# A change to a kernel

A Trainium2 kernel in Tile. Each change is traced through the code before it is run; then its result is given, and at the end why.

## The inputs

From the reference program:

~~~python
D_MODEL = 1024
BATCH = 1
SEQ = 1024
DEPTH = 1
DEC_BATCH = 1
DEC_SEQ = 1024
PAST_LEN = 128
N_META = 16
GRID_W = 64
HEAD_DIM = 64
N_Q_HEADS = 8
N_KV_HEADS = 2
ATTN_WIDTH = N_Q_HEADS * HEAD_DIM
KV_WIDTH = N_KV_HEADS * HEAD_DIM
LRU_WIDTH = D_MODEL - ATTN_WIDTH
LRU_BLOCKS = 8
LRU_BLOCK_W = LRU_WIDTH // LRU_BLOCKS
IN_WIDTH = ATTN_WIDTH + 2 * KV_WIDTH + 2 * LRU_WIDTH
CONV_W = 4
CONV_LEFT = 2
LRU_C = 8.0
ROPE_AXIS_DIM = HEAD_DIM // 2
ROPE_THETA = 10000.0
Q_BLOCK = 128
FFN_HIDDEN = -(-8 * D_MODEL // (3 * 256)) * 256
EPS = 1e-6
kernel_name = "hymba_griffin_axial_gqa_encoder"
_drawn_inputs = setup_inputs
def setup_inputs(seed: int = 0) -> dict:
    key = jax.random.key(seed)
    ks = jax.random.split(key, 24)
    f32 = jnp.float32
    nrm = lambda k, shape, scale: scale * jax.random.normal(k, shape, f32)
    gain = lambda k, shape: 1.0 + 0.02 * jax.random.normal(k, shape, f32)
    u = jax.random.uniform(ks[14], (DEPTH, 2, LRU_WIDTH), f32, minval=0.9, maxval=0.999)
    s = u ** (1.0 / LRU_C)
    lru_lam = jnp.log(s) - jnp.log1p(-s)
    return {
        "x_prompt": jax.random.normal(ks[0], (BATCH, SEQ, D_MODEL), f32),
        "x_sample": jax.random.normal(ks[1], (DEC_BATCH, DEC_SEQ, D_MODEL), f32),
        "meta_tokens": nrm(ks[2], (N_META, D_MODEL), 1.0),
        "norm_mix_g": gain(ks[3], (DEPTH, D_MODEL)),
        "w_in": nrm(ks[4], (DEPTH, D_MODEL, IN_WIDTH), D_MODEL ** -0.5),
        "q_norm_g": gain(ks[5], (DEPTH, HEAD_DIM)),
        "k_norm_g": gain(ks[6], (DEPTH, HEAD_DIM)),
        "conv_w": nrm(ks[7], (DEPTH, CONV_W, LRU_WIDTH), CONV_W ** -0.5),
        "conv_b": nrm(ks[8], (DEPTH, LRU_WIDTH), 0.01),
        "lru_w_a": nrm(ks[9], (DEPTH, 2, LRU_BLOCKS, LRU_BLOCK_W, LRU_BLOCK_W), LRU_BLOCK_W ** -0.5),
        "lru_b_a": nrm(ks[10], (DEPTH, 2, LRU_WIDTH), 0.01),
        "lru_w_x": nrm(ks[11], (DEPTH, 2, LRU_BLOCKS, LRU_BLOCK_W, LRU_BLOCK_W), LRU_BLOCK_W ** -0.5),
        "lru_b_x": nrm(ks[12], (DEPTH, 2, LRU_WIDTH), 0.01),
        "lru_lam": lru_lam,
        "attn_out_g": gain(ks[15], (DEPTH, ATTN_WIDTH)),
        "lru_out_g": gain(ks[16], (DEPTH, LRU_WIDTH)),
        "w_out": nrm(ks[17], (DEPTH, D_MODEL, D_MODEL), D_MODEL ** -0.5),
        "norm_ffn_g": gain(ks[18], (DEPTH, D_MODEL)),
        "w_gate_up": nrm(ks[19], (DEPTH, D_MODEL, 2 * FFN_HIDDEN), D_MODEL ** -0.5),
        "w_down": nrm(ks[20], (DEPTH, FFN_HIDDEN, D_MODEL), FFN_HIDDEN ** -0.5),
        "final_norm_g": gain(ks[21], (D_MODEL,)),
    }
def setup_inputs(seed=0):
    import zlib
    import numpy as np
    out = dict(_drawn_inputs(seed))
    spreads = {}
    factors = {'q_norm_g': 4.66,
     'k_norm_g': 4.675,
     'lru_b_a': 21.95,
     'lru_b_x': 8.0,
     'attn_out_g': 14.993,
     'lru_out_g': 15.025,
     'norm_ffn_g': 5.18,
     'final_norm_g': 7.489}
    for name, (base, spread) in spreads.items():
        noise = np.random.default_rng([zlib.crc32(name.encode()), seed]).standard_normal(out[name].shape)
        drawn = base * np.exp(spread * noise) if base else spread * noise
        out[name] = __import__('jax').numpy.asarray(drawn.astype(out[name].dtype))
    for name, factor in factors.items():
        out[name] = (out[name] * factor).astype(out[name].dtype)
    return out
~~~

## The kernel

This version passes the check below. Parts that the changes do not touch are left out, as marked.

~~~python
from contextlib import ExitStack
import concourse.bass as bass
import concourse.tile as tile
from concourse import mybir
from concourse._compat import with_exitstack
from concourse.masks import make_identity
F32 = mybir.dt.float32
F32R = mybir.dt.float32r
AF = mybir.ActivationFunctionType
ALU = mybir.AluOpType
AX = mybir.AxisListType
PSUM = bass.MemoryType.PSUM
P = 128
D = 1024
KD = D // P
NT = 1024
TT = NT // P
NM = 16
L = NT + NM
# ... lines 20 to 22 left out
LW = 512
CT = LW // P
# ... lines 25 to 34 left out
def cols(ap):
    n = 1
    for d in ap.shape[1:]:
        n *= d
    return n
class Engine:
# ... lines 41 to 48 left out
    def __init__(self, eng, kind, plan):
        self.eng, self.kind, self.plan, self.free, self.sqrt = eng, kind, plan, 0.0, False
        self.cold, self.win, self.busy = True, 0, 0.0
# ... lines 52 to 59 left out
    def __getattr__(self, op):
        fn = getattr(self.eng, op)
        def emit(*args, **kw):
            plan = self.plan
# ... lines 64 to 68 left out
            ins = [a for a in aps if not any(a is o for o in aps[:1])]
# ... lines 70 to 101 left out
class Plan:
    LEAD = 0.3
    def __init__(self):
        self.now = self.end = self.dma = 0.0
        self.depth = 0
        self.tasks = []
        self.tiles = {}
        self.slots = {}
        self.last = {}
        self.bufs = {"rope_sm": 1, "_sm_": 4, "_ps_g_": 5, "_ps_d_": 3}
    @staticmethod
    def key(ap):
        dims = list(ap.ap)
        lo = ap.offset % dims[0][0] if dims[0][0] else ap.offset
        hi = lo + 1
# ... lines 117 to 155 left out
    def done(self, ins, outs, end):
# ... lines 157 to 174 left out
    def spawn(self, g, wait=0.0):
        self.tasks.append([self.now + wait, g])
        return g
    def tick(self, us=0.0):
        self.now += us
        for e in list(self.tasks):
            if e[0] <= self.now + 1e-6:
                end, self.end = self.end, 0.0
                self.depth += 1
                try:
                    wait = next(e[1])
                    e[0] = max(self.now + 0.05, self.end - self.LEAD) if wait is None else self.now + wait
                except StopIteration:
                    self.tasks.remove(e)
                self.depth -= 1
                self.end = max(self.end, end)
    def live(self, *gs):
        return any(e[1] is g for e in self.tasks for g in gs)
    def wait_for(self, cond):
        while not cond():
            self.now = max(self.now, min(e[0] for e in self.tasks))
            self.tick()
    def finish(self, *gs):
        self.wait_for(lambda: not self.live(*gs))
# ... lines 199 to 202 left out
def hymba_kernel(ctx, tc, ins, outs, dbg=None):
    nc = tc.nc
    plan = Plan()
# ... lines 206 to 208 left out
    spawn, tick, live, wait_for, finish, drain = (
        plan.spawn, plan.tick, plan.live, plan.wait_for, plan.finish, plan.drain)
    sb = ctx.enter_context(tc.tile_pool(name="sb", bufs=1))
    ctx.enter_context(tc.manual_schedule())
    def slot(tag, shape, dt=F32, name=None):
        return sb.tile(shape, dt, tag=tag, name=name or tag)
    def fv(ap):
        return ap.bitcast(F32)
    def dump(name, ap):
        if dbg is not None and name in dbg:
# ... lines 219 to 226 left out
    sm = ctx.enter_context(tc.tile_pool(name="sm", bufs=4))
# ... lines 228 to 230 left out
    meta_lru = sb.tile([P, CT, NM], F32, name="meta_lru")
# ... lines 232 to 244 left out
    def setup_rope(T_, arena):
        T_.rope_k = False
        arena2 = slot(S_Z[2], [P, 1024], name="setup2")
        gq_b = arena[:, 0:HD]
        sync.dma_start(out=gq_b, in_=bcast_rows(ins["q_norm_g"][0]))
        sync.dma_start(out=gk_b, in_=bcast_rows(ins["k_norm_g"][0]))
        rc = arena2[:, 0:512].rearrange("p (t d) -> p t d", d=HD)
        rs = arena2[:, 512:1024].rearrange("p (t d) -> p t d", d=HD)
        sync.dma_start(out=rc, in_=ins["rope"][0].rearrange("(t p) d -> p t d", p=P))
        sync.dma_start(out=rs, in_=ins["rope"][1].rearrange("(t p) d -> p t d", p=P))
        yield 8.0
        for nm, g, scale in (("k", gk_b, 1.0), ("q", gq_b, 0.125)):
            T_.rope_k = nm == "q"
            if nm == "q":
                yield 30.0
            gs = arena[:, 128:192] if nm == "q" else arena[:, 192:256]
            pool.tensor_scalar(gs, g, scale, None, ALU.mult)
            pool.tensor_tensor(ropeC[nm], rc, gs[:, None, :].to_broadcast([P, TT, HD]), ALU.mult)
            yield
            gv = gs.rearrange("p (a b c) -> p a b c", a=2, b=2)
            for a in range(2):
                for b in range(2):
                    c0 = a * 32 + b * 16
                    pool.tensor_tensor(
                        ropeS[nm][:, :, c0:c0 + 16],
                        rs[:, :, c0:c0 + 16],
                        gv[:, a, 1 - b, :][:, None, :].to_broadcast([P, TT, 16]),
                        ALU.mult,
                    )
                yield
    def setup_lru(arena):
# ... lines 276 to 307 left out
    def rstd(src_ss, n, width, cols=1):
# ... lines 309 to 313 left out
    class WStream:
        def __init__(self, items, lo_eng, hi_dve=False):
            self.hi_dve = hi_dve
            self.items = items
            self.n_load = 0
            self.n_split = 0
            self.raw = {}
            self.out = {}
            self.lo_eng = lo_eng
        def load(self):
            i = self.n_load
            if i >= len(self.items):
                return
            self.n_load += 1
            raw = slot(f"wr{i % 2}", [P, 4, 256], name="wraw")
            for dst, src in self.items[i]:
                sync.dma_start(out=raw[:, :, dst], in_=src)
            self.raw[i] = raw
        def split(self, hi=None, lo=None):
            i = self.n_split
            if i >= len(self.items):
                return
            self.n_split += 1
            raw = self.raw.pop(i)
            hi = slot(f"wh{i % 2}", [P, 4, 256], F32R, name="whi") if hi is None else hi
            lo = slot(f"wl{i % 2}", [P, 4, 256], F32R, name="wlo") if lo is None else lo
            if self.hi_dve and 4 <= i < 10:
                dve.tensor_copy(hi, raw)
            else:
                act.copy(hi, raw)
            self.lo_eng(i).tensor_tensor(lo, raw, fv(hi), ALU.subtract)
            self.out[i] = (hi, lo)
        def prime(self, n_split=1):
            self.load()
            self.load()
            for _ in range(n_split):
                self.split()
        def take(self, i, ahead=True):
            if ahead:
                while self.n_split < min(i + 2, len(self.items)):
                    self.split()
                    self.load()
            return self.out.pop(i)
    def wcols(w, kh, c0, n):
        return w[kh * 512:(kh + 1) * 512, c0:c0 + n].rearrange("(k p) c -> p k c", p=P)
    def mm3(out, lh, ll, rh, rl, first, last):
        pe.matmul(out, lhsT=lh, rhs=rh, start=first, stop=False)
        pe.matmul(out, lhsT=lh, rhs=rl, start=False, stop=False)
        pe.matmul(out, lhsT=ll, rhs=rh, start=False, stop=last)
    def chain(*gs):
        for g in gs:
            yield from g
    S_Q = [f"s{i}" for i in range(4)]
    S_Z = [f"s{i}" for i in range(4, 8)]
    S_K, S_C, S_CH, S_CL, S_XIN, S_GW, S_GR = (f"s{i}" for i in range(10, 17))
    w_in = ins["w_in"][0]
    w_out = ins["w_out"][0]
    def norm_task(src, dst, g_b, n):
        ss = sm.tile([P, 1], F32, tag="ss", name="ss")
        act.activation(dst[:n], src[:n], AF.Square, accum_out=ss[:n])
        yield
        r = rstd(ss[:n], n, D)
        yield
        dve.scalar_tensor_tensor(dst[:n], src[:n], r[:n], g_b[:n], ALU.mult, ALU.mult)
    def trans_half(mk, xn, xs, c0, n, hf):
        tp = mk([P, 4, P], "tp")
        for i in range(4):
            k = hf * 4 + i
            pe.transpose(tp[:, i, :n], xn[:n, k * P:(k + 1) * P], idf[:n, :n])
        hi, lo = xs[hf][:, :, c0:c0 + n], xs[2 + hf][:, :, c0:c0 + n]
        act.copy(hi, tp[:, :, :n])
        dve.tensor_tensor(lo, tp[:, :, :n], fv(hi), ALU.subtract)
    class Trunk:
# ... lines 387 to 403 stand in the diff
        T.xt = {}
        T.xn = {}
    def xs_alloc(T, hf):
        for i, tag in enumerate((T.xa, T.xb)[hf]):
            T.xs[hf + 2 * i] = slot(tag, [P, 4, L], F32R, name="xs" + tag)
    XT_TAGS, XN_TAGS = [S_CH, S_CL] + S_Q[0:2], [S_XIN, S_GW] + S_Q[2:4]
    def xload(T, t):
        T.xt[t] = slot(XT_TAGS[t % 4], [P, D], name="xt")
        sync.dma_start(out=T.xt[t], in_=T.x[t * P:(t + 1) * P, :])
    def xnorm(T, t):
        T.xn[t] = slot(XN_TAGS[t % 4], [P, D], name="xn")
        yield from norm_task(T.xt.pop(t), T.xn[t], T.g, P)
        if t + 4 < TT:
            xload(T, t + 4)
    def xload_all(T, ts):
        for t in ts:
            if t in (4, 5):
                if t == 4:
                    T.xv = slot("V", [P, 2, D], name="xv")
                T.xn[t] = T.xv[:, t - 4]
            else:
                T.xn[t] = slot((S_CH, S_CL, "s2", "s3", None, None, S_XIN, S_GW)[t], [P, D], name="xn")
            sync.dma_start(out=T.xn[t], in_=T.x[t * P:(t + 1) * P, :])
    def xnorm_all(T, ts, mk):
        for t in ts:
            ss = sm.tile([P, 2], F32, tag="ssf", name="ssx")
            for hf in range(2):
                act.activation(mk([P, 512], "jk"), T.xn[t][:, hf * 512:hf * 512 + 512], AF.Square,
                               accum_out=ss[:, hf:hf + 1])
            yield
            pool.tensor_tensor(ss[:, 0:1], ss[:, 0:1], ss[:, 1:2], ALU.add)
            r = rstd(ss[:, 0:1], P, D)
            yield
            dve.scalar_tensor_tensor(T.xn[t], T.xn[t], r, T.g, ALU.mult, ALU.mult)
            yield
            T.xdone.add(t)
    def xtrans_all(T, hf, ts, mk, gap):
        for t in ts:
            while t not in T.xdone:
                yield
            trans_half(mk, T.xn[t], T.xs, NM + t * P, P, hf)
            yield gap
    def p1(T, b):
        T.st = ExitStack()
        ps = T.ps = T.st.enter_context(tc.tile_pool(name="ps", bufs=1, space=PSUM))
        st = ExitStack()
        ps_a = st.enter_context(tc.tile_pool(name="ps_a", bufs=1, space=PSUM))
# ... lines 451 to 459 stand in the diff
            return xs[k // 4][:, k % 4], xs[2 + k // 4][:, k % 4]
        ktok = slot(S_K, [P, TT, P], name="ktok")
        vst = slot("V", [P, TT, NKV, P], F32R, name="vst")
        qtok = []
        def norm_rope(ps, dst, C, S, nt, H, tmp, prev, done):
            n = nt * H * HD
            while live(*prev):
                yield
            xnn, sq = tmp(n)
            act.activation(sq.rearrange("p (t d) -> p t d", t=nt), ps, AF.Square)
            yield
            ss = sm.tile([P, nt * H], F32, tag=f"ssh{nt * H}", name="ssh")
# ... lines 472 to 474 left out
            r = rstd(ss, P, HD, nt * H)
            yield
            for t in range(nt):
                dve.tensor_tensor(
                    xnn[:, t * H * HD:(t + 1) * H * HD].rearrange("p (h d) -> p h d", d=HD),
                    ps[:, t, :].rearrange("p (h d) -> p h d", d=HD),
                    r[:, t * H:(t + 1) * H][:, :, None].to_broadcast([P, H, HD]), ALU.mult)
            done.append(1)
            while b == 0 and not T.rope_k:
                yield
            def swapped(eng, bb):
                for t in range(nt):
                    sl = slice(t * H * HD, (t + 1) * H * HD)
# ... lines 488 to 502 left out
        r_tasks, r_done, live_c = [], {}, {}
# ... lines 504 to 516 left out
        def q_ropes():
# ... lines 518 to 522 left out
            for qc, t in ((1, 0), (0, 2), (1, 2), (0, 4), (1, 4), (0, 6), (1, 6)):
                while (qc, t) not in r_done:
                    yield
                yield from q_rope(qc, t, rope_tmp(lambda: sm.tile([P, D], F32, tag="rope", name="ropet", bufs=1)))
                yield ROPE_GAP
        def kv_post(ps, t, nt, tmp, prev):
            vs = ps[:, :, 128:256].rearrange("p t (v d) -> p t v d", v=NKV)
            act.copy(vst[:, t:t + nt, :, 0:HD], vs)
            yield
            dve.tensor_tensor(vst[:, t:t + nt, :, HD:P], vs, fv(vst[:, t:t + nt, :, 0:HD]), ALU.subtract)
            yield from norm_rope(ps[:, :, 0:128], ktok[:, t:t + nt, :], ropeC["k"][:, t:t + nt, :],
                                 ropeS["k"][:, t:t + nt, :], nt, NKV, tmp, prev,
                                 r_done.setdefault(t, []))
        def kv_meta_post(kp):
            vs = kp[:, 128:256].rearrange("p (v d) -> p v d", v=NKV)
            act.copy(vmeta[:, :, 0:HD], vs)
            yield
            dve.tensor_tensor(vmeta[:, :, HD:P], vs, fv(vmeta[:, :, 0:HD]), ALU.subtract)
            tmp = slot(S_Q[3], [P, 512], name="ropem")[:NM, 0:256]
            act.copy(tmp[:, 128:256], kp[:, 0:128])
            act.activation(tmp[:, 0:128], tmp[:, 128:256], AF.Square)
            yield
            ss = sm.tile([P, NKV], F32, tag="ssh2", name="ssh")
            dve.tensor_reduce(ss[:NM], tmp[:, 0:128].rearrange("p (h d) -> p h d", d=HD), AX.X, ALU.add)
            yield
            r = rstd(ss[:NM], NM, HD, NKV)
            yield
            for v in range(NKV):
                dve.scalar_tensor_tensor(
                    kmeta[:, v * HD:(v + 1) * HD], tmp[:, 128 + v * HD:128 + (v + 1) * HD],
                    r[:NM, v:v + 1], gk_b[:NM], ALU.mult, ALU.mult)
        def conv_done(ct):
            wait_for(lambda: ct in live_c)
            finish(live_c[ct])
        def tok_half(ps, c0, n, wh, wl, hf, first, last):
            for k in range(4):
                xh, xl = xk(hf * 4 + k)
                mm3(ps, xh[:, c0:c0 + n], xl[:, c0:c0 + n], wh[:, k, :], wl[:, k, :],
                    first and k == 0, last and k == 3)
        def q_mm(qc, wbase, order, ready):
            banks = []
            for kh in range(2):
                wh, wl = ws.take(wbase + kh)
                for t in range(TT):
                    i = t // 2
                    if kh == 0 and t % 2 == 0:
                        ready(order[i])
                        banks.append(bank(order[i], [P, 2, 256], "qp"))
                    tok_half(banks[i][:, t % 2, :], NM + t * P, P, wh, wl, kh,
                             kh == 0 and t % 2 == 0, kh == 1 and t % 2 == 1)
                    if t % 2 == 1 and kh == 1:
                        if not qtok:
                            wait_for(lambda: CT - 1 in live_g)
                            qtok.extend(slot(S_Q[i], [P, 2, 512], name=f"qtok{i}") for i in range(4))
# ... lines 577 to 650 stand in the diff
            more = slot("s2", [P, 2, 512], name="ltr")
            B_["ltr"] = [arena[:, 3 * NB_ + 512 * i:3 * NB_ + 512 * (i + 1)] for i in range(3)] + [more[:, 0], more[:, 1]]
            gwr = B_["gwr"] = slot(S_GR, [P, 4, P], name="gwr")
            pool.memset(gwr, 0.0)
            B_["ch"] = slot(S_CH, [P, L], F32R, name="ch")
            B_["cl"] = slot(S_CL, [P, L], F32R, name="cl")
            B_["gwt"] = slot(S_GW, [P, 2, 4, P], F32R, name="gwt")
            gw_load(0)
        def gw_load(ct):
            for e in range(2):
                for i, nm in enumerate(("lru_w_a", "lru_w_x")):
                    sync.dma_start(
                        out=B_["gwr"][e * 64:(e + 1) * 64, 2 * i:2 * i + 2, e * 64:(e + 1) * 64],
                        in_=ins[nm][0, :, 2 * ct + e].rearrange("d i j -> i d j"))
        def gate_task(ct, d, c0, c1):
            arena, la, lv, lw, ltr, ch, cl, gwt = (B_[k] for k in ("arena", "la", "lv", "lw", "ltr", "ch", "cl", "gwt"))
            n = c1 - c0
            o = c0 if d == 0 else NT + c0
            if n == NM:
                tr = arena[:, 8192 - NM:]
            else:
                tr = ltr[cnt[0] % (5 if ct < CT - 1 else 3)]
# ... lines 673 to 678 stand in the diff
                act.activation(dst, gp[:, :n], AF.Tanh, scale=0.5, bias=hb[:, d, ct:ct + 1])
            yield
            act.activation(a, tr, AF.Exp, scale=c2[:, d, ct:ct + 1], bias=c2[:, d, ct:ct + 1])
            act.activation(tr, tr, AF.Tanh, scale=c2n[:, d, ct:ct + 1], bias=c2n[:, d, ct:ct + 1])
            dve.scalar_tensor_tensor(v, v, 1.0, css[ct % 2][:, c0:c1], ALU.add, ALU.mult)
            yield
            pool.tensor_tensor(w_, a, a, ALU.mult)
            yield
            dve.scalar_tensor_tensor(w_, w_, 1.0, tr, ALU.add, ALU.mult)
        def conv_task(ct):
            xin, cs = xins[ct % 2], css[ct % 2]
            dve.tensor_scalar(cs, xin[:, 0:L], convw[:, ct, 0:1], convb[:, ct:ct + 1], ALU.mult, ALU.add)
            dve.scalar_tensor_tensor(cs, xin[:, 1:1 + L], convw[:, ct, 1:2], cs, ALU.mult, ALU.add)
            yield
            dve.scalar_tensor_tensor(cs, xin[:, 2:2 + L], convw[:, ct, 2:3], cs, ALU.mult, ALU.add)
            dve.scalar_tensor_tensor(cs, xin[:, 3:3 + L], convw[:, ct, 3:4], cs, ALU.mult, ALU.add)
            yield
        sf, sr = slice(0, L), slice(L, NB_)
        live_f, live_r, live_g, live_z = {}, {}, {}, {}
        def lru_task(ct):
# ... lines 699 to 708 stand in the diff
            la, lv, lw, ch, cl, gwt, gwr = (B_[k] for k in ("la", "lv", "lw", "ch", "cl", "gwt", "gwr"))
# ... lines 710 to 716 stand in the diff
            dve.tensor_tensor(cl, cs, fv(ch), ALU.subtract)
            yield
            live_g[ct] = []
            for i, (d, c0, c1) in enumerate([(0, 0, NM), (0, NM, NM + 512), (0, NM + 512, L),
                                             (1, NM + 512, L), (1, NM, NM + 512)]):
                if ct and i == 0:
                    while ct - 1 not in live_f or live(live_f[ct - 1]):
                        yield
                if ct and i == 3:
                    while ct - 1 not in live_r or live(live_r[ct - 1]):
                        yield
                while ct == CT - 1 and i > 3 and live(live_g[ct][i - 3]):
                    yield
                live_g[ct].append(spawn(gate_task(ct, d, c0, c1)))
                if i:
# ... lines 732 to 741 stand in the diff
                mul.tensor_tensor(lv[:, sf], lv[:, sf], lw[:, sf], ALU.mult)
                yield
                dve.tensor_tensor_scan(lv[:, 0:NM], la[:, 0:NM], lv[:, 0:NM], 0.0, ALU.mult, ALU.add)
                yield
                dve.tensor_tensor_scan(rec, la[:, NM:L], lv[:, NM:L], lv[:, NM - 1:NM], ALU.mult, ALU.add)
            def rev():
                yield
                mul.tensor_tensor(lv[:, sr], lv[:, sr], lw[:, sr], ALU.mult)
# ... lines 750 to 753 left out
                (pool if ct < CT - 1 else dve).tensor_tensor(rec, rec, lv[:, sr], ALU.add)
            live_f[ct] = spawn(fwd())
            live_r[ct] = spawn(rev())
            yield
            while live(live_f[ct], live_r[ct], *live_z[ct]):
                yield
            yield
            dve.scalar_tensor_tensor(z[ct], z[ct], 0.25, rec, ALU.mult, ALU.mult)
        def gelu_task(ct, o, r0):
            t = z[ct][:, r0:r0 + 512]
            act.activation(t, o, AF.Square, scale=GELU_A ** 0.5)
            yield
            dve.scalar_tensor_tensor(t, t, 1.0, o, ALU.add, ALU.mult)
            yield
            act.activation(t, t, AF.Tanh, scale=GELU_S)
# ... lines 769 to 808 stand in the diff
            zw = T.zw = [slot(t, [P, CT, NT], F32R, name="zw") for t in T.xa]
            zs = T.zs = slot("wl0", [P, NT], name="zs")
            zq = slot("wh0", [P, NT], name="zq")
            for ct in range(CT):
                while live(lru_tasks[ct]):
                    yield
                act.mul(zw[0][:, ct], z[ct], g_lru[:, ct:ct + 1])
                act.activation(zs if ct == 0 else zq, z[ct], AF.Square)
                yield
                dve.scalar_tensor_tensor(zw[1][:, ct], z[ct], g_lru[:, ct:ct + 1], fv(zw[0][:, ct]),
                                         ALU.mult, ALU.subtract)
                if ct:
                    dve.tensor_tensor(zs, zs, zq, ALU.add)
                T.n_z = ct + 1
                yield
        def h_task():
            while live(T.k_task, *lru_tasks):
                yield
            T.h = slot("H", [P, TT, D], name="h")
# ... lines 828 to 834 stand in the diff
            tps = []
            for c0 in (0, 512, 1024):
                tp = bank(f"a{c0 // 512}", [P, 512], "ktp")
                tps.append(tp)
                if c0 < NT:
                    for i in range(4):
                        pe.transpose(tp[:, i * P:(i + 1) * P], ktok[:, c0 // P + i, :], idf)
                else:
                    pe.transpose(tp[:, :NM], kmeta, idf[:NM, :NM])
            yield
            parts = []
            for i, tp in enumerate(tps):
                cc = slice(i * 512, min(i * 512 + 512, L))
                n = cc.stop - cc.start
                for v in range(NKV):
                    same = slice(v * HD, (v + 1) * HD)
                    act.copy(kh_[v][same, cc], tp[same, :n])
                    parts.append((v, same, slice((1 - v) * HD, (2 - v) * HD), cc, tp[same, :n]))
            for v, same, other, cc, src in parts:
# ... lines 854 to 869 stand in the diff
            pass
        T.q1 = q_mm(1, 12, ("d1", "t0", "t1", "d0"), ready)
        for kh, t in T.q1:
            if t == 0:
                T.k_task = spawn(k_prep())
                spawn(h_task())
            if t == TT - 1:
                break
        T.z_task = spawn(z_task())
        finish(T.k_task)
        st.close()
        T.r_done = r_done
        T.vst, T.qtok = vst, qtok
    def attention(T, b):
        vst, qtok, kh_, kl_ = T.vst, T.qtok, T.kh, T.kl
        bank, bank_t = T.bank, T.bank_t
        T.tset = (0, 1)
        S = T.st.enter_context(tc.tile_pool(name="ps_s", bufs=1, space=PSUM)).tile([P, 3, 512], F32, name="S")
        dve.memset(S[:, 2, 346:348], NEG)
        def out_block(aw, wt, t, c0, n, r, tmp=None):
            op = bank("d1", [P, 512], "op")[:, :n]
            cs_ = slice(c0, c0 + n)
            for ct in range(CT):
                a_h, a_l = aw(ct)
                w_h, w_l = wt(ct)
                mm3(op, a_h, a_l, w_h, w_l, ct == 0, ct == CT - 1)
                if ct < CT - 1 and (n == 512 or ct == 1):
                    yield
            if tmp is None:
                dve.scalar_tensor_tensor(T.h[:, t, cs_], op, r, T.h[:, t, cs_], ALU.mult, ALU.add)
            else:
                act.mul(tmp[:, c0 // 512], op, r)
# ... lines 902 to 908 left out
        def wl_split(ck, raw):
            hi = slot(("wh1", "s7")[ck % 2], [P, CT, 256], F32R, name="wLh")
            lo = slot(("wl1", "wl0")[ck % 2], [P, CT, 256], F32R, name="wLl")
# ... lines 912 to 916 left out
        def out_l():
# ... lines 918 to 932 left out
            for ck in range(4):
# ... lines 934 to 936 left out
                hi, lo = wl_t[ck]
# ... lines 938 to 951 left out
        T.l_done = False
# ... lines 953 to 969 left out
        def qs_prep(qb, pr):
            wait_for(lambda: len(T.r_done.get((pr // 2, qb * 2), "")) > 2)
# ... lines 972 to 1007 left out
        def p_trans(j, part):
            u = (j // 2) % 2
            pt = p_t[j][0]
            cols = slice((j % 2) * P, (j % 2 + 1) * P)
# ... lines 1012 to 1016 left out
            hi, lo = pt_b[u][:, 0, ks, cols], pt_b[u][:, 1, ks, cols]
# ... lines 1018 to 1076 left out
        T.n_pv = T.a_begun = T.a_done = T.n_x2 = T.n_sub = 0
# ... lines 1078 to 1093 left out
            g2 = sm.tile([P, D], F32, tag="rope", name="gffn", bufs=1)
# ... lines 1095 to 1145 left out
        for _ in pvs:
# ... lines 1147 to 1149 left out
        for _ in range(2):
            next(filler)
        T.ffn_begin()
        xs = T.x2s = [slot(t, [P, 4, NT], F32R, name="x2" + t) for t in T.xb]
        early = []
        for _ in filler:
# ... lines 1156 to 1160 left out
        T.n_early = len(early)
        dump(f"h1{b}", T.h)
        T.st.close()
    def ffn(T, b, nxt):
# ... lines 1165 to 1167 left out
        ps_g = st.enter_context(tc.tile_pool(name="ps_g", bufs=5, space=PSUM))
        ps_d = st.enter_context(tc.tile_pool(name="ps_d", bufs=3, space=PSUM))
        ws = T.ws2
        x2a = [slot(t, [P, 4, NT], F32R, name="x2" + t) for t in T.xa]
        xs = [T.x2s[0], x2a[0], T.x2s[1], x2a[1]]
        def x2t(hf, ts):
            for t in ts:
                wait_for(lambda: T.n_x2 > t)
                trans_half(lambda sh, nm: ps_d.tile(sh, F32, tag="d", name=nm), T.x2[t], xs, t * P, P, hf)
# ... lines 1177 to 1179 left out
        def wd_load(t):
            raw = slot((S_CH, S_CL)[t % 2], [P, D], name="wdraw")
            sync.dma_start(out=raw, in_=ins["w_down"][0, t * P:(t + 1) * P, :])
            if t % 3 == 1:
                both = slot("V", [P, 2, D], F32R, name="wdv")
                hi, lo = both[:, 0], both[:, 1]
            else:
                a_, b_ = ("s6", "s7") if t % 3 == 0 else (S_K, S_C)
                hi = slot(a_, [P, D], F32R, name="wdh")
                lo = slot(b_, [P, D], F32R, name="wdl")
# ... lines 1190 to 1192 left out
        def gu(t, side=iter(()), begin=lambda kh: None):
            accs = [ps_g.tile([P, 512], F32, tag="g", name="gu") for _ in range(4)]
            ah = slot(f"s{2 * (t % 3)}", [P, NT], F32R, name="acth")
            al = slot(f"s{2 * (t % 3) + 1}", [P, NT], F32R, name="actl")
            for kh in range(2):
                wh, wl = ws.take(2 * t + kh)
                begin(kh)
                for i in range(4):
                    w0 = (i % 2) * P
                    c0 = (i // 2) * 512
                    for k in range(4):
                        kk = kh * 4 + k
# ... lines 1205 to 1217 left out
        def down(ts, tmps=None):
            for t in range(TT):
                for hf in range(2):
                    op = ps_d.tile([P, 512], F32, tag="d", name="dn")
                    cs_ = slice(hf * 512, hf * 512 + 512)
                    for i, ht in enumerate(ts):
                        ah, al = act_t[ht]
                        wh, wl = wd_t[ht]
# ... lines 1226 to 1229 left out
                    else:
                        tmp = tmps[:, t % 2]
# ... lines 1232 to 1246 left out
        for _ in x2t(0, range(T.n_early, 4)):
            pass
        side = chain(x2t(0, range(4, 8)), x2t(1, range(8)))
        for _ in range(2):
# ... lines 1251 to 1291 left out
        if nxt is not None:
# ... lines 1293 to 1297 left out
            def rest():
                spawn(xnorm_all(nxt, (6, 7), mk_g), 3.0)
                while live(nxt.tr):
                    yield
                yield from xtrans_all(nxt, 1, (0, 2, 3, 4, 5, 1), mk_g, 0.8)
                for hf in range(2):
                    yield from xtrans_all(nxt, hf, (6, 7), mk_g, 0.8)
# ... lines 1305 to 1320 left out
    def ffn_stream(T):
        wgu = ins["w_gate_up"][0]
        items = []
# ... lines 1324 to 1329 left out
        T.ws2 = WStream(items, lambda i: pool if i % 2 else dve)
# ... lines 1331 to 1334 left out
    for T in trunks:
        T.ffn_begin = lambda T=T: ffn_stream(T)
    T = trunks[0]
# ... lines 1338 to 1345 left out
    T.nx = []
# ... lines 1347 to 1367 left out
def build(inputs, dbg_shapes=None):
# ... lines 1369 to 1371 left out
    arrays, ins = {}, {}
# ... lines 1373 to 1375 left out
        return nc.dram_tensor(name, a.shape, mybir.dt.from_np(a.dtype), kind="ExternalInput").ap()
    xs = [put("in_x_prompt", inputs["x_prompt"]), put("in_x_sample", inputs["x_sample"])]
    ins["x"] = [a[0] for a in xs]
    for n in _INS:
        ins[n] = put("in_" + n, inputs[n])
    ins["rope"] = put("in_rope", rope_tables())
    outs = [nc.dram_tensor(f"out_{i}", (1, NT, D), F32, kind="ExternalOutput").ap()[0] for i in range(2)]
# ... lines 1383 to 1391 left out
~~~

## The check

Each version is built for the chip and then run in the instruction-level simulator with its race detector on. The run must end, and the outputs must be finite and agree with the reference within bounds. A version can fail by a data race, a semaphore race, a deadlock, NaN or inf, wrong values, a read of memory that it has not written, or a refusal by the build. The simulator fills memory that was never written with NaN and refuses most reads of bytes that still belong to an earlier tile. Tile gives a tile its slot at its first write; tiles of one tag take their slots in the order in which the code first writes them, while other ready work may be reordered; a deadlock over slots is found when the kernel is built. The race detector takes semaphore waits and drains, with what follows from them, as order. Queue order serves between TensorE's matmuls and transposes, except in the row-tile case below; on another engine it does not order a compute instruction's write after an earlier compute instruction's read, whatever the distance. It also counts as data races, when nothing orders them, two engines on one PSUM bank and 32-partition quadrant, reads included; two matmuls from different row tiles of one tiling mode into one bank and quadrant; and two Pool instructions in which different Q7 cores both read or both write the same 16 partitions, the cores being counted from each operand's start partition. A wait on an engine's compute instruction covers its earlier compute instructions. Most reads of SBUF or PSUM bytes last written under another tensor's name are refused, padding included.

## Change 1, to the kernel above

~~~diff
--- before.py
+++ after.py
@@ -387,17 +387,19 @@
         pass
     def p1_begin(T, b):
         T.x = ins["x"][b]
-        items = [[(slice(0, 256), wcols(w_in, kh, 512, 256))] for kh in range(2)]
+        kv = [[(slice(0, 256), wcols(w_in, kh, 512, 256))] for kh in range(2)]
+        items = []
         for ct in range(CT):
             for kh in range(2):
                 items.append([
                     (slice(0, 128), wcols(w_in, kh, 768 + ct * P, P)),
                     (slice(128, 256), wcols(w_in, kh, 1280 + ct * P, P)),
                 ])
+        items[2 * b:2 * b] = kv
         for c0 in (0, 256):
             for kh in range(2):
                 items.append([(slice(0, 256), wcols(w_in, kh, c0, 256))])
-        T.ws = WStream(items, lambda i: pool if 4 <= i else dve, True)
+        T.ws = WStream(items, lambda i: pool if i >= (4 if b else 2) else dve, True)
         T.xa, T.xb = (("XH0", "XL0"), ("XH1", "XL1"))[::1 if b == 0 else -1]
         T.xs = [None] * 4
         T.g = sm.tile([P, D], F32, tag="rope", name="gmix", bufs=1)
@@ -451,9 +453,15 @@
         T.tset, T.ti = (0, 1, 2), 0
         def bank(tag, shape, name):
             return (ps_a if tag[0] == "a" else ps).tile(shape, F32, tag=tag, name=name)
+        last_t = {}
         def bank_t(shape, name):
             T.ti += 1
-            return bank(f"t{T.tset[T.ti % len(T.tset)]}", shape, name)
+            i = T.tset[T.ti % len(T.tset)]
+            last_t[i] = bank(f"t{i}", shape, name)
+            return last_t[i]
+        def next_t():
+            t = last_t.get(T.tset[(T.ti + 1) % len(T.tset)])
+            return 0.0 if t is None else plan.last.get(t.name, 0.0) - plan.now
         T.bank, T.bank_t = bank, bank_t
         ws, xs = T.ws, T.xs
         def xk(k):
@@ -577,74 +585,20 @@
                         spawn(q_post(banks[i], t - 1, qc))
                     tick()
                     yield kh, t
-        w0, w1 = ws.take(0, False), ws.take(1, False)
-        def xm_task():
-            xm = slot(S_C, [P, D], name="xm")
-            xmn = slot("H", [P, D], name="xmn")
-            sync.dma_start(out=xm[:NM], in_=ins["meta_tokens"])
-            yield 6.0
-            yield from norm_task(xm, xmn, T.g, NM)
-            yield
-            for hf in range(2):
-                trans_half(bank_t, xmn, xs, 0, NM, hf)
-        if b == 0:
-            for hf in range(2):
-                xs_alloc(T, hf)
-            nx = T.nx
-            xm = spawn(xm_task(), 16.0)
-            setup = slot(S_Z[3], [P, 1024], name="setup")
-            rp, lr = spawn(setup_rope(T, setup)), spawn(setup_lru(setup), 20.0)
-        def early_splits():
-            ws.split(slot(S_CH, [P, 4, 256], F32R, name="w2h"), slot(S_CL, [P, 4, 256], F32R, name="w2l"))
-            ws.load()
-            yield
-            if b == 0:
-                while live(xm):
-                    yield
-                w3 = slot("H", [P, 2, 4, 256], F32R, name="w3")
-                ws.split(w3[:, 0], w3[:, 1])
-            else:
-                ws.split(slot("s6", [P, 4, 256], F32R, name="w3h"), slot("s7", [P, 4, 256], F32R, name="w3l"))
-            ws.load()
-        for t in range(TT + 1):
-            if t == 6:
-                early = spawn(early_splits())
-            if b == 0 and t + 2 < TT:
-                nx.append(spawn(xnorm(T, t + 2)))
-            if b == 0 and t < TT:
-                finish(nx[t])
-            if t > 2:
-                wait_for(lambda: t < 5 or r_done.get(t - 5))
-            if t:
-                kp = bank(("a2", "a1", "d0", "d1")[t % 4], [P, 1, 256], "qp0")
-            for hf in range(2):
-                if b == 0 and t < TT:
-                    trans_half(bank_t, T.xn[t], xs, NM + t * P, P, hf)
-                tick()
-                if t:
-                    tok_half(kp[:, 0], NM + (t - 1) * P, P, *(w0, w1)[hf], hf, hf == 0, hf == 1)
-                tick()
-            if t:
-                if t % 4 == 1:
-                    ktmp = slot(S_Z[t // 4], [P, 4, 2, P], name="kropet")
-                r_tasks.append(spawn(kv_post(kp, t - 1, 1, lambda n, r=ktmp[:, (t - 1) % 4]: (r[:, 0], r[:, 1]), [])))
-        if b == 0:
-            finish(xm)
-            mp = bank("t0", [NM, 256], "mp")
-            for kh in range(2):
-                tok_half(mp, 0, NM, *(w0, w1)[kh], kh, kh == 0, kh == 1)
-            r_tasks.append(spawn(kv_meta_post(mp)))
-        r0_tasks = list(r_tasks)
-        finish(early)
+        r0_tasks = []
         z = {}
         NB_ = L + NT
         B_ = {}
-        xins = [slot(t, [P, L + 4], name="xin") for t in ("s0", S_XIN)]
-        for xin in xins:
-            pool.memset(xin[:, 0:2], 0.0)
-            pool.memset(xin[:, L + 2:L + 3], 0.0)
-        css = [slot(t, [P, L], name="c") for t in ("s1", S_C)]
+        xins, css = [], []
         cnt = [0]
+        def xin_of(ct):
+            if ct == len(xins) and ct < 2:
+                xin = slot(("s0", S_XIN)[ct], [P, L + 4], name="xin")
+                pool.memset(xin[:, 0:2], 0.0)
+                pool.memset(xin[:, L + 2:L + 3], 0.0)
+                xins.append(xin)
+                css.append(slot(("s1", S_C)[ct], [P, L], name="c"))
+            return xins[ct % 2]
         def lru_buffers():
             arena = B_["arena"] = slot("H", [P, 8192], name="arena")
             B_["la"], B_["lv"], B_["lw"] = (arena[:, i * NB_:(i + 1) * NB_] for i in range(3))
@@ -673,6 +627,8 @@
                 cnt[0] += 1
             a, v, w_ = la[:, o:o + n], lv[:, o:o + n], lw[:, o:o + n]
             for i, (dst, hb) in enumerate(((tr, hb_a), (v, hb_x))):
+                while next_t() > 0.1:
+                    yield next_t()
                 gp = bank_t([P, 512], "gp")
                 m = 2 * i + d
                 mm3(gp[:, :n], gwt[:, 0, m, :], gwt[:, 1, m, :], ch[:, c0:c1], cl[:, c0:c1], True, True)
@@ -699,10 +655,10 @@
             while b == 0 and live(lr):
                 yield
             live_c[ct] = spawn(conv_task(ct))
-            while live(live_c[ct]) or (ct and (ct - 1 not in live_g or live(*live_g[ct - 1]))):
+            while live(live_c[ct]) or T.n_g < ct:
                 yield
             if ct == 0:
-                while lru_mm.done < 1 or b == 1 and live(T.after):
+                while T.n_mm < 1 or b == 1 and live(T.after):
                     yield
                 lru_buffers()
                 yield 2.5
@@ -710,7 +666,7 @@
             cs = css[ct % 2]
             dve.tensor_copy(gwt[:, 0], gwr)
             yield
-            pool.tensor_tensor(gwt[:, 1], gwr, fv(gwt[:, 0]), ALU.subtract)
+            dve.tensor_tensor(gwt[:, 1], gwr, fv(gwt[:, 0]), ALU.subtract)
             if ct + 1 < CT:
                 gw_load(ct + 1)
             dve.tensor_copy(ch, cs)
@@ -732,10 +688,13 @@
                     yield
             while live(*live_g[ct]):
                 yield
+            T.n_g = ct + 1
             yield
             for sg in (sf, sr):
                 act.activation(lw[:, sg], lw[:, sg], AF.Sqrt)
             yield
+            while ct == 0 and (T.n_kv == 0 or live(*r0_tasks)):
+                yield
             rec = sm.tile([P, NT], F32, tag="rope", name="rec", bufs=1)
             mul = pool if ct < CT - 1 else dve
             def fwd():
@@ -769,40 +728,145 @@
             yield
             dve.scalar_tensor_tensor(t, t, 1.0, o, ALU.add, ALU.mult)
         lin_chunks = [(0, 348), (348, 694), (694, L)] if b == 0 else [(NM, NM + 512), (NM + 512, L)]
-        def lru_mm(ct, wbase):
-            pin = [bank(f"a{i}", [P, 512], "pin") for i in range(len(lin_chunks))]
-            pg = [bank(f"d{i}", [P, 512], "pg") for i in range(2)]
-            accs = [(pin[i][:, :c1 - c0], 0, c0, c1) for i, (c0, c1) in enumerate(lin_chunks)]
-            accs += [(pg[i], 128, NM + 512 * i, NM + 512 * (i + 1)) for i in range(2)]
+        NPIN = len(lin_chunks)
+        lru_tasks = []
+        T.n_g = T.n_mm = T.n_kv = 0
+        class LruMM:
+            def __init__(self, ct, w):
+                self.ct, self.w = ct, w
+                self.o = {}
+            def cols(self, ai):
+                return lin_chunks[ai] if ai < NPIN else (NM + 512 * (ai - NPIN), NM + 512 * (ai - NPIN + 1))
+            def piece(self, ai, kh, evac=True):
+                ct, lin = self.ct, ai < NPIN
+                c0, c1 = self.cols(ai)
+                if kh == 0:
+                    self.o[ai] = bank(f"a{ai}" if lin else f"d{ai - NPIN}", [P, 512], "pin" if lin else "pg")
+                o = self.o[ai][:, :c1 - c0]
+                wh, wl = self.w[kh]
+                ws_ = slice(0, P) if lin else slice(P, 2 * P)
+                for k in range(4):
+                    xh, xl = xk(kh * 4 + k)
+                    mm3(o, wh[:, k, ws_], wl[:, k, ws_], xh[:, c0:c1], xl[:, c0:c1], kh == 0 and k == 0, kh == 1 and k == 3)
+                    if k == 1:
+                        tick()
+                if kh == 1 and evac:
+                    self.evac(ai)
+                tick()
+            def evac(self, ai):
+                ct, lin, o = self.ct, ai < NPIN, self.o[ai]
+                c0, c1 = self.cols(ai)
+                o = o[:, :c1 - c0]
+                if ct > 1:
+                    conv_done(ct - 2)
+                if lin:
+                    xin = xin_of(ct)
+                    act.copy(xin[:, 2 + c0:2 + c1], o)
+                    if ai == 0:
+                        if b == 0:
+                            pool.tensor_copy(meta_lru[:, ct, :], xin[:, 2:2 + NM])
+                        else:
+                            pool.tensor_copy(xin[:, 2:2 + NM], meta_lru[:, ct, :])
+                    if c1 == L:
+                        lru_tasks.append(spawn(lru_task(ct)))
+                else:
+                    if ct not in z:
+                        finish(*r0_tasks)
+                        z[ct] = slot(S_Z[ct], [P, NT], name=f"z{ct}")
+                    live_z.setdefault(ct, []).append(spawn(gelu_task(ct, o, c0 - NM)))
+            def both(self, ai):
+                for kh in range(2):
+                    self.piece(ai, kh, False)
+            def rest(self, pins=range(NPIN)):
+                for ais in (pins, range(NPIN, NPIN + 2)):
+                    for kh in range(2):
+                        for ai in ais:
+                            self.piece(ai, kh)
+                        if kh == 0 and ais is not pins:
+                            ws.split()
+                            ws.load()
+                ws.split()
+                ws.load()
+                T.n_mm = self.ct + 1
+        first = ws.take(0, False), ws.take(1, False)
+        def xm_task():
+            xm = slot(S_C, [P, D], name="xm")
+            sync.dma_start(out=xm[:NM], in_=ins["meta_tokens"])
+            yield 6.0
+            yield from norm_task(xm, xmn, T.g, NM)
+            yield
+            for hf in range(2):
+                trans_half(bank_t, xmn, xs, 0, NM, hf)
+        def split_task(bufs):
+            for hi, lo in bufs:
+                ws.split(hi, lo)
+                ws.load()
+                yield
+        def kv_mm(t, tag, w, tmp):
+            kp = bank(tag, [P, 1, 256], "qp0")
+            for hf in range(2):
+                tok_half(kp[:, 0], NM + t * P, P, *w[hf], hf, hf == 0, hf == 1)
+                tick()
+                yield
+            r_tasks.append(spawn(kv_post(kp, t, 1, lambda n: (tmp[:, 0], tmp[:, 1]), [])))
+        if b == 0:
+            for hf in range(2):
+                xs_alloc(T, hf)
+            wx = slot("H", [P, 4, 4, 256], F32R, name="wx")
+            xmn = slot(S_GR, [P, D], name="xmn")
+            second = (wx[:, 0], wx[:, 1]), (wx[:, 2], wx[:, 3])
+            xm = spawn(xm_task(), 9.0)
+            early = spawn(split_task(second), 12.0)
+            setup = slot(S_Z[3], [P, 1024], name="setup")
+            rp, lr = spawn(setup_rope(T, setup)), spawn(setup_lru(setup), 20.0)
+            nx = T.nx
+            for t in range(TT + 1):
+                if t + 2 < TT:
+                    nx.append(spawn(xnorm(T, t + 2)))
+                if t < TT:
+                    finish(nx[t])
+                if t > 3:
+                    wait_for(lambda: r_done.get(t - 4))
+                if t % 4 == 1:
+                    ktmp = slot(S_Z[t // 4], [P, 4, 2, P], name="kropet")
+                kv = kv_mm(t - 1, ("a2", "d0", "d1")[t % 3], first, ktmp[:, (t - 1) % 4]) if t else iter(())
+                for hf in range(2):
+                    if t < TT:
+                        trans_half(bank_t, T.xn[t], xs, NM + t * P, P, hf)
+                    tick()
+                    next(kv, None)
+                next(kv, None)
+                if t == 4:
+                    finish(early, xm)
+                    mm0 = LruMM(0, second)
+                    mm0.both(0)
+                elif t == 7:
+                    mm0.both(1)
+            mm0.both(2)
+            for ai in range(NPIN):
+                mm0.evac(ai)
+            mp = bank("t0", [NM, 256], "mp")
             for kh in range(2):
-                wh, wl = ws.take(wbase + kh)
-                for ai, (o, w0, c0, c1) in enumerate(accs):
-                    for k in range(4):
-                        kk = kh * 4 + k
-                        xh, xl = xk(kk)
-                        mm3(o, wh[:, k, w0:w0 + P], wl[:, k, w0:w0 + P], xh[:, c0:c1], xl[:, c0:c1],
-                            kk == 0, kk == KD - 1)
-                        if k == 1:
-                            tick()
-                    if kh == 1:
-                        if ct > 1:
-                            conv_done(ct - 2)
-                        xin = xins[ct % 2]
-                        if w0 == 0:
-                            act.copy(xin[:, 2 + c0:2 + c1], o)
-                            if ai == 0:
-                                if b == 0:
-                                    pool.tensor_copy(meta_lru[:, ct, :], xin[:, 2:2 + NM])
-                                else:
-                                    pool.tensor_copy(xin[:, 2:2 + NM], meta_lru[:, ct, :])
-                            if c1 == L:
-                                lru_tasks.append(spawn(lru_task(ct)))
-                        else:
-                            if ct not in z:
-                                finish(*r0_tasks)
-                                z[ct] = slot(S_Z[ct], [P, NT], name=f"z{ct}")
-                            live_z.setdefault(ct, []).append(spawn(gelu_task(ct, o, c0 - NM)))
-                    tick()
+                tok_half(mp, 0, NM, *first[kh], kh, kh == 0, kh == 1)
+            r_tasks.append(spawn(kv_meta_post(mp)))
+        else:
+            second = [tuple(slot(tag, [P, 4, 256], F32R, name="wkv") for tag in tags)
+                      for tags in (("s6", "s7"), ("s3", "s5"))]
+            early = spawn(split_task(second))
+            mm0 = LruMM(0, first)
+        mm0.rest(() if b == 0 else range(NPIN))
+        if b == 1:
+            finish(early)
+            ktmp = sm.tile([P, 4, 2, P], F32, tag="rope", name="kropet", bufs=1)
+            for t in range(TT):
+                if t > 3:
+                    finish(r_tasks[t - 4])
+                for _ in kv_mm(t, ("a2", "a0", "a1", "d0")[t % 4], second, ktmp[:, t % 4]):
+                    pass
+        r0_tasks = list(r_tasks)
+        T.n_kv = TT
+        for ct in range(1, CT):
+            LruMM(ct, (ws.take(2 + 2 * ct, False), ws.take(3 + 2 * ct, False))).rest()
         def z_task():
             while live(T.k_task):
                 yield
@@ -828,7 +892,7 @@
             for t in range(TT):
                 sync.dma_start(out=T.h[:, t, :], in_=T.x[t * P:(t + 1) * P, :])
         def k_prep():
-            while CT - 1 not in live_g or live(*live_g[CT - 1]):
+            while T.n_g < CT:
                 yield
             T.kh = kh_ = [slot(t, [P, L], F32R, name="kh") for t in (S_C, S_CH)]
             T.kl = kl_ = [slot(t, [P, L], F32R, name="kl") for t in (S_CL, S_GW)]
@@ -854,16 +918,11 @@
                 dve.tensor_tensor(kl_[v][same, cc], src, fv(kh_[v][same, cc]), ALU.subtract)
                 sync.dma_start(out=fv(kh_[v][other, cc]), in_=fv(kh_[v][same, cc]))
                 sync.dma_start(out=fv(kl_[v][other, cc]), in_=fv(kl_[v][same, cc]))
-        lru_tasks = []
-        lru_mm.done = 0
-        for ct in range(CT):
-            lru_mm(ct, 2 + 2 * ct)
-            lru_mm.done = ct + 1
         T.n_z = 0
         T.ropes = spawn(q_ropes())
         def ready(o):
             if o[0] == "t":
-                wait_for(lambda: CT - 1 in live_g and not live(*live_g[CT - 1]))
+                wait_for(lambda: T.n_g == CT)
             if o[0] == "d":
                 finish(*live_z[CT - 1][int(o[1]):int(o[1]) + 1])
         for _ in q_mm(0, 10, ("a0", "a1", "d0", "a2"), ready):
~~~

### Trace

1. The hunks, in order.
- `p1_begin`: the kv items go in at index `2*b`; `lo_eng` is Pool from item 2 (b=0) or 4 (b=1).
- `bank_t` records `last_t`; new `next_t` reads `plan.last`.
- The kv loop is removed from its place; `xin_of` allocates `s0`/`S_XIN` and `s1`/`S_C` lazily.
- `gate_task` yields on `next_t()`.
- `lru_task` waits on `T.n_g` and `T.n_mm`.
- `gwt[:, 1]` moves from Pool to DVE.
- `T.n_g` is set; `rec` (tag `rope`) of ct 0 waits for the kv tasks.
- `LruMM` replaces `lru_mm`; new kv loops; `wx` in `H`, `xmn` in `S_GR`, `wkv` in s6, s7, s3, s5, `ktmp` in `rope`; banks a0–a2, d0, d1.
- `k_prep` and `ready` use `T.n_g`; the ct loop moves up.

2. Weight stream, b=0. Items are kv 0–1, ct0 2–3, ct1 4–5, up to q 10–13. `first` takes 0 and 1, the same two items the old code took. `split_task` puts 2 and 3 into `wx`. `rest(())` skips the pins. It splits item 4 into wh0/wl0 after kh 0 of the gates, then item 5 into wh1/wl1. Does that displace the kv weights early? The `mp` matmuls, their last readers, are traced before `mm0.rest`. For ct=1, item 6 enters wh0 after the last kh 0 piece and item 7 enters wh1 after all pieces. ct=3 takes 8, 9 and splits 10, 11, so `take(10)` finds `n_split` = 12. Every index matches.

3. Weight stream, b=1. `items[2:2] = kv` gives ct0 0–1, kv 2–3, ct1 4–5. `second` must receive 2 and 3, so `early` must split twice before the first `ws.split()` in `rest`. Six pieces and twelve `tick()` calls lie before that call, and `early` is spawned with no delay and needs two steps. `lo_eng` writes F32R SBUF from either Pool or DVE, with SBUF inputs only, which both engines can reach.

4. `xs` columns, b=0. `both(0)` at t=4 reads columns 0:348, which is meta plus token tiles 0–2 (16+384 = 400). `finish(early, xm)` covers meta and `wx`, and tiles 0–4 are transposed. `both(1)` at t=7 reads 348:694, up to tile 5 (678/128). `both(2)` follows the loop. `start` is at kh 0, k 0 and `stop` at kh 1, k 3, with one group per bank. kv matmuls between the `both` calls go to other banks, so no written-bits are cleared.

5. Banks, b=0. kv t=1..8 uses d0, d1, a2, d0, d1, a2, d0, d1. a0 and a1, held until `evac`, are never in that set. Trip t reuses the bank of kv index t−4, and `wait_for(lambda: r_done.get(t - 4))` waits for `done.append(1)`, which follows that task's last PSUM read. The task is spawned by the third `next(kv, None)`, so the condition can be met. `both(2)` takes a2 two trips after kv 5 was spawned.

6. `r0_tasks` is still `[]` when `z[0] = slot("s4")` is taken in `mm0.rest`, so that `finish` waits for nothing. Is s4 busy? For b=0 it holds `ktmp` of kv 0–3. `r_done[3]` was seen at t=7, and only the rope steps remain, which depend on Pool tables and not on later matmuls. For b=1 no new tile uses s4. `z[1]` in s5 comes after `r0_tasks = list(r_tasks)`, and its `finish` covers the second `ktmp` (b=0) and the kv matmuls reading `wkv` (b=1).

7. Tags `H` and `S_GR`. `arena` follows `wx` only once `T.n_mm` reaches 1, which is the last line of `rest`. `gwr` follows `xmn`, finished at t=4, and `pool.memset(gwr, 0.0)` writes it whole. `xmn` is written and read on `[:16]` only. `wx` is 16,384 B against 32,768 B for `arena`. `xmn` is 4,096 B against 2,048 B for `gwr`. Other users of `S_GR` are left out, so the SBUF total cannot be formed.

8. `xin_of`. For ct 0 and 1 the pads 0:2 and L+2 are set at the first `evac`. Columns 2..L+1 come from the ACT copies, and for b=1 the first 16 come from `meta_lru`, written in b=0 by the same branch. `conv_task` reads at most column L+2 and is spawned only after the chunk with `c1 == L`. s0, s1 and `S_XIN` held `xt`/`xn` tiles whose readers all precede the end of the loop.

9. Tag `rope`, b=1, one buffer. The order is `gmix`, `ktmp`, `rec`. Could `rec` be written first and block `ktmp`? `while ct == 0 and (T.n_kv == 0 or live(*r0_tasks))` holds it until every kv task has ended. `ktmp[:, t % 4]` and the bank are reused after `finish(r_tasks[t - 4])`, and for b=1 `r_tasks[i]` is kv i.

10. Banks, b=1. kv t=0..7 uses a2, a0, a1, d0 twice. t=3 takes d0 from `pg`, eight ticks after its `gelu_task` was spawned. `LruMM(1)` then takes a0 (kv 5) and a1 (kv 6) with no `finish`. Only four printed ticks separate the spawn of kv 6 from the first matmul into a1, and its last PSUM read is about five steps in. The new tile waits for the old one's release. A cycle needs work behind it on TensorE that an instruction fixed ahead of kv 6's remaining steps waits for, for example a gate matmul with its ACT or DVE consumer. That depends on whether `emit` ticks and on modelled time, both left out. In this kernel `tc.manual_schedule()` keeps each engine's written order, and kv 6's reads need only earlier matmuls, so a cycle is possible but does not follow from the printed lines.

11. `css` reuse. `conv_task(ct+2)` overwrites `css[ct % 2]` with no wait on the gates of ct. It is now traced after 6 of 10 pieces instead of 8 (b=0). The gates of ct 0 start after `T.n_mm` = 1, and a full `LruMM` plus six pieces, about 190 matmuls with two ticks a piece, lie before conv 2. The margin shrinks by two pieces and remains.

12. `next_t` returns a finite wait that falls as `plan.now` advances, so the loop ends. How `plan.last` is keyed, and `t.name`, are left out; a missing key yields 0.0 and no wait. `gwt[:, 1]` on DVE follows `dve.tensor_copy(gwt[:, 0], gwr)`, a tracked read after write; both inputs are in SBUF and start at partition 0. `T.n_g` is set once `live(*live_g[ct])` is false, so it matches the removed conditions. `lr`, `xmn` and `lru_tasks` are bound before use.

13. For b=1, s0, s1, s3–s7 are first written earlier than before. What `T.after` allocates is left out.

14. Weighing. No fault is certain on the printed lines. The possible ones rank as a slot deadlock at a0/a1 (step 10) or against `T.after` (step 13), a space refusal from `S_GR` (step 7), and wrong values through `css` (step 11). The riskiest new access that can be settled is `ktmp` in the single `rope` slot, closed by the `T.n_kv == 0 or live(*r0_tasks)` wait. The version is expected to pass, with moderate confidence.

Verdict before the run: it passes the check (chance of passing: 54 in 100).

### Result

The version passed the check.

## Why change 1 passed

A near version deadlocked:

~~~text
DeadlockException: Deadlock detected!
Tile kropet_11335 (needed by I-11380, InstActivation from kernel.py::100) is waiting for a slot of tag 'rope' of pool 'sm' (bufs=1); all of that tag's slots are held by kropet_11162.
Tile wraw_11696 (needed by I-11697, InstDMACopy from kernel.py::77) is waiting for a slot of tag 'wr0' of pool 'sb' (bufs=1); all of that tag's slots are held by wraw_11112.
Tile gp_11447 (needed by I-11448, InstMatmult from kernel.py::100) is waiting for a slot of tag 't1' of pool 'ps' (bufs=1); all of that tag's slots are held by gp_11432.
If the tiles on a line above must be live at the same time, raise bufs= for their tag or give some of them another tag.
[cut]
~~~

From that version to this one:

~~~diff
--- before.py
+++ after.py
@@ -794,8 +794,8 @@
             sync.dma_start(out=xm[:NM], in_=ins["meta_tokens"])
             yield 6.0
-            yield from norm_task(xm, wx[:, 4], T.g, NM)
+            yield from norm_task(xm, xmn, T.g, NM)
             yield
             for hf in range(2):
-                trans_half(bank_t, wx[:, 4], xs, 0, NM, hf)
+                trans_half(bank_t, xmn, xs, 0, NM, hf)
         def split_task(bufs):
             for hi, lo in bufs:
@@ -813,7 +813,7 @@
             for hf in range(2):
                 xs_alloc(T, hf)
-            wx = slot("H", [P, 5, D], name="wx")
-            wxr = wx[:, 0:4].bitcast(F32R).rearrange("p i (k c) -> p i k c", k=4)
-            second = (wxr[:, 0], wxr[:, 1]), (wxr[:, 2], wxr[:, 3])
+            wx = slot("H", [P, 4, 4, 256], F32R, name="wx")
+            xmn = slot(S_GR, [P, D], name="xmn")
+            second = (wx[:, 0], wx[:, 1]), (wx[:, 2], wx[:, 3])
             xm = spawn(xm_task(), 9.0)
             early = spawn(split_task(second), 12.0)
@@ -858,9 +858,8 @@
         if b == 1:
             finish(early)
+            ktmp = sm.tile([P, 4, 2, P], F32, tag="rope", name="kropet", bufs=1)
             for t in range(TT):
                 if t > 3:
-                    wait_for(lambda: r_done.get(t - 4))
-                if t % 4 == 0:
-                    ktmp = sm.tile([P, 4, 2, P], F32, tag="rope", name="kropet", bufs=1)
+                    finish(r_tasks[t - 4])
                 for _ in kv_mm(t, ("a2", "a0", "a1", "d0")[t % 4], second, ktmp[:, t % 4]):
                     pass
~~~

For b=1 the rope scratch lives in tag `rope`, which has one slot (`bufs=1`, in the code and in the message). A second tile of that tag can be written only after every access of the first.

The near version allocated under `if t % 4 == 0`, so it made two `kropet` tiles. At t=4 it waited only for `r_done.get(t - 4)`, which is kv 0 reaching `done.append(1)`; the rope steps of kv 0, and kv 1–3, could still need the first tile. The message shows `kropet_11335`, needed by activation I-11380, waiting on `kropet_11162`. That activation is likely the `AF.Square` of kv 4. The whole cycle is not printed. Likely the remaining users of the old tile, and the Tanh that frees `gp_11432`, stood behind blocked instructions, so the `t1` and `wr0` lines are likely consequences.

The passing version allocates `ktmp` once, before the loop, so the `rope` slot does not pass from one `kropet` tile to another inside it. `finish(r_tasks[t - 4])` ends the task that used slice `t % 4` before the next is traced. The `rec` tile, in the same tag, is held back by `T.n_kv == 0 or live(*r0_tasks)`. Removing either wait alone: not run.

The b=0 loop also allocates twice, but in different tags, `s4` and `s5`.

On a chip. No chip run of this version is shown, and a pass in the simulator leaves that open.

The trace in hindsight. The forecast was right. Step 9 decided it: one `ktmp`, slices reused after `finish(r_tasks[t - 4])`. Step 14 credited the `rec` wait; the near run points to the single allocation.

Step 10, "eight ticks after its `gelu_task` was spawned": nine (1 + 2 + 3×2).

Step 13, "s3–s7 are first written earlier than before": s4 is written later, as `z[0]` after 7 pieces (84 matmuls), where the old `ktmp` took it after 24.

Step 12, "it matches the removed conditions": `T.n_g` is stricter. `live_g[ct]` starts empty and grows across yields, so the old test could already pass before every gate of ct was spawned.

Steps 7, 10, 12 and 13 rested on left-out lines, step 11 on a timing margin. The build settles the a0/a1 and `T.after` deadlocks and the space; the simulator run settles `css`.

To carry over. When a change moves scratch for overlapping tasks into a tag with `bufs=1`, count the allocations of that tag. Check for each one that no remaining access to the earlier tile stands behind its first write: waiting for the end of every task using the earlier tile ensures this, a midway flag of one task alone does not.
